# First FFN phase: its own PSUM pool with single-bank tags in place of the two-bank tile, later pool swap, and rebalanced buffer counts for ada weights and down-projection outputs

A Trainium2 kernel in Tile, reviewed for correctness before it was run.

## The reference

~~~python
import math
import jax
import jax.numpy as jnp
from jax import lax
import numpy as np
D_MODEL = 1024
BATCH = 1
SEQ = 512
DEPTH = 1
CTX_LEN = 256
GRID_W = 64
EPS = 1e-6
N_MOD = 9
D_FF = 2816
GLA_HEADS = 4
GLA_DK = D_MODEL // 8
GLA_DV = D_MODEL // 4
GLA_RANK = 16
GLA_TAU = 16.0
GLA_CHUNK = 64
DIFF_HEADS = 8
DIFF_DH = D_MODEL // 16
Q_BLOCK = 128
ROPE_BASE = 10000.0
GLA_QK = GLA_HEADS * GLA_DK
GLA_V = GLA_HEADS * GLA_DV
DIFF_QK = DIFF_HEADS * 2 * DIFF_DH
DIFF_V = DIFF_HEADS * 2 * DIFF_DH
IN_SPLITS = (GLA_QK, GLA_QK, GLA_V, GLA_V, 2 * GLA_RANK, DIFF_QK, DIFF_QK, DIFF_V, 2 * D_MODEL)
IN_COLS = 2 * GLA_QK + 2 * GLA_V + 2 * GLA_RANK + 2 * DIFF_QK + DIFF_V + 2 * D_MODEL
kernel_name = 'hybrid_gla_diffattn_macaron_dit'
def _rmsnorm(x, g):
    xf = x.astype(jnp.float32)
    y = xf * lax.rsqrt(jnp.mean(xf * xf, axis=-1, keepdims=True) + EPS)
    return (y * g.astype(jnp.float32)).astype(x.dtype)
def _modnorm(h, g, shift, scale):
    return _rmsnorm(h, g) * (1.0 + scale) + shift
def _swiglu(h, w1, w3, w2):
    return (jax.nn.silu(h @ w1) * (h @ w3)) @ w2
def _split_cols(p):
    idx = np.cumsum(IN_SPLITS)[:-1].tolist()
    return jnp.split(p, idx, axis=-1)
def _axial_rope(t, row, col):
    half = DIFF_DH // 2
    quarter = half // 2
    inv = ROPE_BASE ** (-np.arange(quarter, dtype=np.float32) / quarter)
    def rot(u, pos):
        ang = pos.astype(jnp.float32)[:, None] * inv[None, :]
        cos = jnp.cos(ang)[None, :, None, None, :].astype(u.dtype)
        sin = jnp.sin(ang)[None, :, None, None, :].astype(u.dtype)
        u1, u2 = u[..., :quarter], u[..., quarter:]
        return jnp.concatenate([u1 * cos - u2 * sin, u2 * cos + u1 * sin], axis=-1)
    return jnp.concatenate([rot(t[..., :half], row), rot(t[..., half:], col)], axis=-1)
def _gla_scan(q, k, v, logf, s0):
    b_, L, h, _ = q.shape
    dv = v.shape[-1]
    n = L // GLA_CHUNK
    def chunks(t):
        return t.astype(jnp.float32).reshape(b_, n, GLA_CHUNK, h, t.shape[-1]).transpose(1, 0, 3, 2, 4)
    tril = jnp.tril(jnp.ones((GLA_CHUNK, GLA_CHUNK), dtype=bool))[:, :, None]
    def step(state, inp):
        qc, kc, vc, gc = inp
        cum = jnp.cumsum(gc, axis=2)
        o_inter = jnp.einsum('bhtd,bhde->bhte', qc * jnp.exp(cum), state)
        rel = jnp.where(tril, cum[:, :, :, None, :] - cum[:, :, None, :, :], -jnp.inf)
        attn = jnp.einsum('bhtd,bhsd,bhtsd->bhts', qc, kc, jnp.exp(rel))
        o_intra = jnp.einsum('bhts,bhse->bhte', attn, vc)
        last = cum[:, :, -1:, :]
        new_state = (jnp.exp(last[:, :, 0, :])[..., None] * state
                     + jnp.einsum('bhsd,bhse->bhde', kc * jnp.exp(last - cum), vc))
        return new_state, o_inter + o_intra
    state, o = lax.scan(step, s0, (chunks(q), chunks(k), chunks(v), chunks(logf)))
    o = o.transpose(1, 0, 3, 2, 4).reshape(b_, L, h, dv)
    return o, state
def _gla_direction(q, k, v, lr, w2, bias, s0, reverse):
    logf = jax.nn.log_sigmoid((lr @ w2 + bias).astype(jnp.float32)) / GLA_TAU
    logf = logf.reshape(q.shape)
    if reverse:
        q, k, v, logf = jnp.flip(q, 1), jnp.flip(k, 1), jnp.flip(v, 1), jnp.flip(logf, 1)
    o, s = _gla_scan(q, k, v, logf, s0)
    if reverse:
        o = jnp.flip(o, 1)
    return o.astype(v.dtype), s
def _gla_heads(q, k, v, L):
    b_ = q.shape[0]
    return (q.reshape(b_, L, GLA_HEADS, GLA_DK) * (GLA_DK ** -0.5),
            k.reshape(b_, L, GLA_HEADS, GLA_DK),
            v.reshape(b_, L, GLA_HEADS, GLA_DV))
def _gla_head_out(o, gate, norm_g, w_branch):
    b_, L = o.shape[:2]
    y = _rmsnorm(o, norm_g.reshape(GLA_HEADS, GLA_DV)).reshape(b_, L, GLA_V)
    return (y * jax.nn.silu(gate)) @ w_branch
def _diff_block(q, k, v, lam):
    s = jnp.einsum('bqhcd,bkhcd->bhcqk', q, k).astype(jnp.float32) * (DIFF_DH ** -0.5)
    p = jax.nn.softmax(s, axis=-1)
    a = p[:, :, 0] - lam * p[:, :, 1]
    return jnp.einsum('bhqk,bkhe->bqhe', a.astype(v.dtype), v)
def _diff_latent(q, k, v, lam):
    b_, L = q.shape[:2]
    nb = L // Q_BLOCK
    qb = q.reshape((b_, nb, Q_BLOCK) + q.shape[2:]).swapaxes(0, 1)
    o = lax.map(lambda qq: _diff_block(qq, k, v, lam), qb)
    return o.swapaxes(0, 1).reshape((b_, L) + o.shape[3:])
def _diff_head_out(o, norm_g, lam_init, w_branch):
    b_, L = o.shape[:2]
    y = _rmsnorm(o, norm_g.reshape(DIFF_HEADS, 2 * DIFF_DH)).reshape(b_, L, DIFF_V)
    return (y * (1.0 - lam_init)) @ w_branch
def setup_inputs(seed: int = 0) -> dict:
    key = jax.random.key(seed)
    ks = jax.random.split(key, 30)
    f32 = jnp.float32
    def nrm(k, shape, scale):
        return jax.random.normal(k, shape, f32) * scale
    def gain(k, shape):
        return 1.0 + 0.02 * jax.random.normal(k, shape, f32)
    L = DEPTH
    return {
        'x': nrm(ks[0], (BATCH, SEQ, D_MODEL), 1.0),
        'c': nrm(ks[1], (BATCH, D_MODEL), 1.0),
        'ctx': nrm(ks[2], (BATCH, CTX_LEN, D_MODEL), 1.0),
        'c_ctx': nrm(ks[3], (D_MODEL,), 1.0),
        'w_ada': nrm(ks[4], (L, D_MODEL, N_MOD * D_MODEL), 0.5 * D_MODEL ** -0.5),
        'b_ada': nrm(ks[5], (L, N_MOD * D_MODEL), 0.02),
        'ffn1_norm': gain(ks[6], (L, D_MODEL)),
        'ffn1_w1': nrm(ks[7], (L, D_MODEL, D_FF), D_MODEL ** -0.5),
        'ffn1_w3': nrm(ks[8], (L, D_MODEL, D_FF), D_MODEL ** -0.5),
        'ffn1_w2': nrm(ks[9], (L, D_FF, D_MODEL), D_FF ** -0.5),
        'mix_norm': gain(ks[10], (L, D_MODEL)),
        'w_in': nrm(ks[11], (L, D_MODEL, IN_COLS), D_MODEL ** -0.5),
        'gla_gate_w2': nrm(ks[12], (L, 2, GLA_RANK, GLA_QK), GLA_RANK ** -0.5),
        'gla_gate_b': nrm(ks[13], (L, 2, GLA_QK), 0.1),
        'gla_out_norm': gain(ks[14], (L, GLA_V)),
        'diff_lambda': nrm(ks[15], (L, 4, DIFF_DH), 0.1),
        'diff_out_norm': gain(ks[16], (L, DIFF_V)),
        'w_branch_gla': nrm(ks[17], (L, GLA_V, D_MODEL), GLA_V ** -0.5),
        'w_branch_diff': nrm(ks[18], (L, DIFF_V, D_MODEL), DIFF_V ** -0.5),
        'w_out': nrm(ks[19], (L, D_MODEL, D_MODEL), D_MODEL ** -0.5),
        'ffn2_norm': gain(ks[20], (L, D_MODEL)),
        'ffn2_w1': nrm(ks[21], (L, D_MODEL, D_FF), D_MODEL ** -0.5),
        'ffn2_w3': nrm(ks[22], (L, D_MODEL, D_FF), D_MODEL ** -0.5),
        'ffn2_w2': nrm(ks[23], (L, D_FF, D_MODEL), D_FF ** -0.5),
        'final_norm': gain(ks[24], (D_MODEL,)),
    }
def reference(x, c, ctx, c_ctx, w_ada, b_ada, ffn1_norm, ffn1_w1, ffn1_w3, ffn1_w2, mix_norm, w_in,
              gla_gate_w2, gla_gate_b, gla_out_norm, diff_lambda, diff_out_norm, w_branch_gla,
              w_branch_diff, w_out, ffn2_norm, ffn2_w1, ffn2_w3, ffn2_w2, final_norm):
    b_, seq, _ = x.shape
    n_ctx = ctx.shape[1]
    rows = seq // GRID_W
    t = jnp.arange(rows * GRID_W, dtype=jnp.int32)
    t_row, t_col = t // GRID_W, t % GRID_W
    s0 = jnp.zeros((b_, GLA_HEADS, GLA_DK, GLA_DV), jnp.float32)
    xl, xc = x, ctx
    for i in range(DEPTH):
        last = i == DEPTH - 1
        lam_init = 0.8 - 0.6 * math.exp(-0.3 * i)
        ml = jnp.split((jax.nn.silu(c) @ w_ada[i] + b_ada[i])[:, None, :], N_MOD, axis=-1)
        mc = jnp.split((jax.nn.silu(c_ctx) @ w_ada[i] + b_ada[i])[None, None, :], N_MOD, axis=-1)
        xl = xl + 0.5 * ml[2] * _swiglu(_modnorm(xl, ffn1_norm[i], ml[0], ml[1]), ffn1_w1[i], ffn1_w3[i], ffn1_w2[i])
        xc = xc + 0.5 * mc[2] * _swiglu(_modnorm(xc, ffn1_norm[i], mc[0], mc[1]), ffn1_w1[i], ffn1_w3[i], ffn1_w2[i])
        gq_l, gk_l, gv_l, gg_l, lr_l, dq_l, dk_l, dv_l, mg_l = _split_cols(
            _modnorm(xl, mix_norm[i], ml[3], ml[4]) @ w_in[i])
        gq_c, gk_c, gv_c, gg_c, lr_c, dq_c, dk_c, dv_c, mg_c = _split_cols(
            _modnorm(xc, mix_norm[i], mc[3], mc[4]) @ w_in[i])
        gq_c, gk_c, gv_c = _gla_heads(gq_c, gk_c, gv_c, n_ctx)
        gq_l, gk_l, gv_l = _gla_heads(gq_l, gk_l, gv_l, seq)
        oc_f, sc_f = _gla_direction(gq_c, gk_c, gv_c, lr_c[..., :GLA_RANK], gla_gate_w2[i, 0], gla_gate_b[i, 0], s0, False)
        oc_b, sc_b = _gla_direction(gq_c, gk_c, gv_c, lr_c[..., GLA_RANK:], gla_gate_w2[i, 1], gla_gate_b[i, 1], s0, True)
        ol_f, _ = _gla_direction(gq_l, gk_l, gv_l, lr_l[..., :GLA_RANK], gla_gate_w2[i, 0], gla_gate_b[i, 0], sc_f, False)
        ol_b, _ = _gla_direction(gq_l, gk_l, gv_l, lr_l[..., GLA_RANK:], gla_gate_w2[i, 1], gla_gate_b[i, 1], sc_b, True)
        y_gla_l = _gla_head_out(ol_f + ol_b, gg_l, gla_out_norm[i], w_branch_gla[i])
        lam = (jnp.exp(jnp.sum(diff_lambda[i, 0] * diff_lambda[i, 1]))
               - jnp.exp(jnp.sum(diff_lambda[i, 2] * diff_lambda[i, 3])) + lam_init)
        dq_l = _axial_rope(dq_l.reshape(b_, seq, DIFF_HEADS, 2, DIFF_DH), t_row, t_col)
        dk_l = _axial_rope(dk_l.reshape(b_, seq, DIFF_HEADS, 2, DIFF_DH), t_row, t_col)
        dv_l = dv_l.reshape(b_, seq, DIFF_HEADS, 2 * DIFF_DH)
        dk_c = dk_c.reshape(b_, n_ctx, DIFF_HEADS, 2, DIFF_DH)
        dv_c = dv_c.reshape(b_, n_ctx, DIFF_HEADS, 2 * DIFF_DH)
        k_all = jnp.concatenate([dk_c, dk_l], axis=1)
        v_all = jnp.concatenate([dv_c, dv_l], axis=1)
        y_diff_l = _diff_head_out(_diff_latent(dq_l, k_all, v_all, lam), diff_out_norm[i], lam_init, w_branch_diff[i])
        ga_l, gb_l = jnp.split(jax.nn.sigmoid(mg_l), 2, axis=-1)
        xl = xl + ml[5] * ((ga_l * y_gla_l + gb_l * y_diff_l) @ w_out[i])
        if not last:
            y_gla_c = _gla_head_out(oc_f + oc_b, gg_c, gla_out_norm[i], w_branch_gla[i])
            od_c = _diff_block(dq_c.reshape(b_, n_ctx, DIFF_HEADS, 2, DIFF_DH), dk_c, dv_c, lam)
            y_diff_c = _diff_head_out(od_c, diff_out_norm[i], lam_init, w_branch_diff[i])
            ga_c, gb_c = jnp.split(jax.nn.sigmoid(mg_c), 2, axis=-1)
            xc = xc + mc[5] * ((ga_c * y_gla_c + gb_c * y_diff_c) @ w_out[i])
            xc = xc + 0.5 * mc[8] * _swiglu(_modnorm(xc, ffn2_norm[i], mc[6], mc[7]), ffn2_w1[i], ffn2_w3[i], ffn2_w2[i])
        xl = xl + 0.5 * ml[8] * _swiglu(_modnorm(xl, ffn2_norm[i], ml[6], ml[7]), ffn2_w1[i], ffn2_w3[i], ffn2_w2[i])
    return _rmsnorm(xl, final_norm)
_drawn_inputs = setup_inputs
def setup_inputs(seed=0):
    import zlib
    import numpy as np
    out = dict(_drawn_inputs(seed))
    spreads = {}
    factors = {'ffn1_norm': 8.0,
     'mix_norm': 8.0,
     'gla_gate_w2': 2.75,
     'gla_gate_b': 8.0,
     'gla_out_norm': 25.507,
     'diff_lambda': 4.778,
     'diff_out_norm': 64.0,
     'ffn2_norm': 33.562,
     'final_norm': 8.032}
    for name, (base, spread) in spreads.items():
        noise = np.random.default_rng([zlib.crc32(name.encode()), seed]).standard_normal(out[name].shape)
        drawn = base * np.exp(spread * noise) if base else spread * noise
        out[name] = jnp.asarray(drawn.astype(out[name].dtype))
    for name, factor in factors.items():
        out[name] = (out[name] * factor).astype(out[name].dtype)
    return out
~~~

## The kernel before

This version passed the check below.

Parts that the change does not touch are left out, as marked.

~~~python
import math
from contextlib import ExitStack
import numpy as np
import concourse.bass as bass
import concourse.tile as tile
from concourse import mybir
from concourse.masks import make_identity
F32 = mybir.dt.float32
F32R = mybir.dt.float32r
I32 = mybir.dt.int32
U8 = mybir.dt.uint8
AF = mybir.ActivationFunctionType
ALU = mybir.AluOpType
AX = mybir.AxisListType
PSUM = bass.MemoryType.PSUM
DRAM = bass.MemoryType.DRAM
P = 128
D = 1024
KT = D // P
TL = 512
TC = 256
T = TL + TC
FF = 2816
NF = FF // P
CHUNKS = [(0, 6), (6, 6), (12, 5), (17, 5)]
CHUNKS1 = [(0, 2)] + [(f, 4) for f in range(2, NF, 4)]
TH, LH, CH = T // 2, TL // 2, TC // 2
EPS = 1e-6
GH = 4
DH = 8
NL = 7
CK = 128
NCK = TL // CK
CW = CK + 1
PW = NCK * CW + TC + 1
C0 = NCK * CW
WPRI = 30
RB, WB = 2, 3
NH = 5
HN = TL // 2
HF = [(0, HN), (HN, HN)]
LAM_INIT = 0.8 - 0.6 * math.exp(-0.3 * 0)
V_BADA = 0
V_FFN1 = 72
V_MIX = 80
V_FFN2 = 88
V_FIN = 96
V_GLA = 104
V_DIFF = 112
V_GB = 120
VW = 128
def layer(tc, a, out, dump=None, stop=None):
    nc = tc.nc
    V, S, G, PE, SY = nc.vector, nc.scalar, nc.gpsimd, nc.tensor, nc.sync
    es = ExitStack()
    def pool(name, bufs=1, **kw):
        return es.enter_context(tc.tile_pool(name=name, bufs=bufs, **kw))
    cst = pool("cst")
    wp = pool("wp")
    hp = pool("hp")
    ps = pool("ps", space=PSUM)
    dr = pool("dr", space=DRAM)
    def big(nm):
        return ps.tile([P, 1024], F32, tag="big", name=nm, bufs=2)
    def sm(nm):
        return ps.tile([P, 512], F32, tag="sm", name=nm, bufs=2)
    def gm(nm):
        return ps.tile([P, 512], F32, tag="gm", name=nm, bufs=2)
    uid = [0]
    def u(s):
        uid[0] += 1
        return f"{s}{uid[0]}"
    def dbg(name, ap):
        if dump is not None and name in dump:
            SY.dma_start(dump[name], ap)
    ident = cst.tile([P, P], F32, name="ident")
    make_identity(nc, ident)
    ones = cst.tile([P, P], F32, name="ones")
    V.memset(ones, 1.0)
    vec = cst.tile([P, VW], F32, name="vec")
    SY.dma_start(vec, a["vecs"])
    mods = cst.tile([P, 72, 2], F32, name="mods")
    modA = cst.tile([P, 5, KT], F32, name="modA")
    loaded = [None]
    def wload(src, w=1024, eng=None, hold=None):
        pl, n, wt = (*hold, w) if hold else (wp, WB, 1024)
        raw = wp.tile([P, 1024], F32, tag="raw", name=u("raw"), bufs=RB)
        hi = pl.tile([P, wt], F32R, tag="whi", name=u("whi"), bufs=n)
        lo = pl.tile([P, wt], F32R, tag="wlo", name=u("wlo"), bufs=n)
# ... lines 90 to 94 left out
        return hi, lo
    def mm3(out_, wh, wl, xh, xlo, first, last):
        PE.matmul(out_, wl, xh, start=first, stop=False)
        PE.matmul(out_, wh, xlo, start=False, stop=False)
        return PE.matmul(out_, wh, xh, start=False, stop=last).ins
    def ada_dot(pool_, junk, sc, j, which):
        w = pool_.tile([P, D], F32, tag="adaw", name=u("adaw"), bufs=3)
        SY.dma_start(w, a["ada"][j - 16])
        for i in which:
            jk = junk()
            V.scalar_tensor_tensor(jk, w, 1.0, sc[:, i, :], op0=ALU.mult, op1=ALU.mult,
                                   accum_out=mods[:, j, i:i + 1])
    def ada_bias(m0, m1, which):
# ... lines 108 to 115 left out
    def newton(pool_, y, v, shp, tag):
        t = pool_.tile(shp, F32, tag=tag + "t", name=u("nt"))
# ... lines 118 to 123 left out
    class Rms:
        def __init__(self, pool_, n):
            self.p, self.n, self.c = pool_, n, 0
            self.acc = pool_.tile([P, n], F32, tag="acc", name=u("acc"), bufs=2)
        def square(self):
# ... lines 129 to 131 left out
            self.sq = self.p.tile([P, self.n], F32, tag="sq", name=u("sq"), bufs=2)
# ... lines 133 to 146 left out
        def scale(self, start=None):
            nt = self.n // P
            pv = sm(u("pv"))
            with tc.issue_after(start) if start else ExitStack():
                for t in range(nt):
                    for i, q in enumerate((self.acc, self.sq)):
                        PE.matmul(pv[:, t:t + 1], q[:, t * P:(t + 1) * P], ones[:, 0:1], start=i == 0, stop=i == 1)
            v = self.p.tile([P, nt], F32, tag="rv", name=u("v"), bufs=2)
            y = self.p.tile([P, nt], F32, tag="ry", name=u("y"), bufs=2)
# ... lines 156 to 158 left out
        def finish(self, R, start=None, after=None):
            if not callable(R):
                R = lambda t, R=R: R[:, t * P:(t + 1) * P]
            nt = self.n // P
            y = self.scale(start)
            with tc.issue_after(after()) if after else ExitStack():
                for t in range(nt):
                    dg = self.p.tile([P, P], F32, tag="dg", name=u("dg"), bufs=3)
# ... lines 167 to 169 left out
    def mod_h(pool_, x_, R, k, m, i, ai, hh, hl):
        n = x_.shape[-1]
        h = pool_.tile([P, n], F32, tag="h", name=u("h"), bufs=2)
# ... lines 173 to 183 left out
    def lat_parts():
        return [hp.tile([P, KT, TL], F32R, tag=t, name=u(t)) for t in ("hH", "hL")]
    def new_h():
        return Parts(lat_parts(), hp.tile([P, 2, KT, TC], F32R, tag="hC", name=u("hC")))
# ... lines 188 to 197 left out
    class Ffn:
# ... lines 199 to 202 left out
        def psum(self):
            t = big(u("h13"))
            v = [t[:, :TL], t[:, TL:]]
            return v, [(lambda o0, n, q=q: q[:, o0:o0 + n]) for q in v]
        def up(self, f):
            pts, ds = self.psum()
            for i in range(2):
                w = wload(self.w13[f, i])
                for k in range(KT):
                    mm_k(ds[i], w, self.h, k, self.segs)
            self.act(f, pts)
        def act(self, f, pts):
            fp, parts = self.fp, [(0, self.tot)] if f < NF - 1 else HF
            s, g = [fp.tile([P, self.tot], F32, tag=t, name=u(t), bufs=2) for t in ("s", "g")]
            gh, gl = [fp.tile([P, self.tot], F32R, tag=t, name=u(t), bufs=8) for t in ("gh", "gl")]
            for o0, n in parts:
                sl = slice(o0, o0 + n)
                S.activation(s[:, sl], pts[0][:, sl], AF.Silu)
            for o0, n in parts:
                sl = slice(o0, o0 + n)
                self.mark = V.tensor_tensor(g[:, sl], s[:, sl], pts[1][:, sl], op=ALU.mult).ins
                S.activation(gh[:, sl], g[:, sl], AF.Copy)
                V.tensor_tensor(gl[:, sl], g[:, sl], gh[:, sl].bitcast(F32), op=ALU.subtract)
# ... lines 226 to 229 left out
        def down(self, f0, nf, m, parts, w=None):
            wh, wl = w or self.down_w(f0, nf, m)
            for x_, o0, n, gt in parts:
                pt = gm(u("dn"))
                for j in range(nf):
                    ks = slice(j * P, (j + 1) * P)
# ... lines 236 to 253 left out
    gate = cst.tile([P, 4, KT], F32, name="gate")
    xs1, xt_es, ffn_es, sf_es = ExitStack(), ExitStack(), ExitStack(), ExitStack()
    bp1 = xt_es.enter_context(tc.tile_pool(name="bp1", bufs=1, side="right"))
    xT = xt_es.enter_context(tc.tile_pool(name="xtp", bufs=1, side="right")).tile([P, KT, 2, TH], F32, name="xT")
    sp0 = ffn_es.enter_context(tc.tile_pool(name="sp0", bufs=1))
    QN = 4 * TH
    homes = [hp.tile([P, KT * TL], F32R, tag=t, name=u(t)) for t in ("hH", "hL", "hC")]
    def quads(t):
        return [t[:, i * QN:(i + 1) * QN].rearrange("p (k n) -> p k n", k=4) for i in range(2)]
    B = {q: quads(t) for q, t in zip((0, 2, 3), homes)}
    B[1] = [pl.tile([P, 4, TH], F32R, tag="s", name=u("b1"), bufs=1) for pl in (sp0, bp1)]
    spare = [t[:, 2 * QN:] for t in homes]
    xs = dr.tile([P, KT, 2, TH], F32, name="xs")
    w13 = a["f1w13"]
    HT = [(0, TH), (TH, TH)]
    h1 = Parts(B)
    h1.at = lambda i, k, o0, n: B[k // 4 * 2 + o0 // TH][i][:, k % 4, :]
    def psum2():
        t = [big(u("h13")) for _ in range(2)]
        return t, [(lambda o0, n, q=q: q[:, o0 // TH * 512:o0 // TH * 512 + TH]) for q in t]
    with tc.tile_pool(name="st", bufs=1) as sp_:
        scT = sp_.tile([P, KT, 32], F32, name="scT")
        V.memset(scT, 0.0)
        SY.dma_start(scT[:, :, 0:2], a["cT"])
        for k in range(0, KT, 2):
            SY.dma_start(xT[:, k:k + 2], a["x"][:, k:k + 2])
        S.activation(scT[:, :, 0:2], scT[:, :, 0:2], AF.Silu)
        xlat, xctx = xT[:, :, :, :LH], xT[:, :, :, LH:]
        r1 = Rms(sp_, T)
        for k in range(KT):
            r1.add2(xlat[:, k], xctx[:, k])
        pts, ds = psum2()
        ws = []
        R = gm(u("R")), gm(u("R"))
        ars = {}
        def ada_sum(k):
            aw = sp_.tile([P, KT, 256], F32, tag="aw", name=u("aw"), bufs=5)
            SY.dma_start(aw, a["ada01"][k])
            if k == 0:
                ws.extend(wload(w13[0, i], eng=G) for i in range(2))
            pa = sm(u("pa"))
            for kk in range(KT):
                g = 32 * (kk % 4)
                mm = PE.matmul(pa[g:g + 32, :256], scT[:, kk, :], aw[:, kk, :], start=kk < 4, stop=kk >= 4,
                               tile_position=(0, g))
            ars[k] = sp_.tile([P, 256], F32, tag="ar", name=u("ar"), bufs=3)
            S.activation(ars[k], pa[:, :256], AF.Copy)
            return mm.ins
        def ada_mods(k):
            pm = sm(u("pm"))
            for q in range(2):
                PE.transpose(pm[:, q * P:(q + 1) * P], ars[k][:, q * P:(q + 1) * P], ident)
            mt = sp_.tile([P, 2, 2], F32, tag="mt", name=u("mt"), bufs=3)
# ... lines 307 to 317 left out
        def tok(k):
# ... lines 319 to 321 left out
            for t in range(2):
                hh, hl = (h1.at(i, k, t * TH, TH) for i in range(2))
                S.activation(hh, xT[:, k, t], AF.Copy)
                last = V.tensor_tensor(hl, xT[:, k, t], hh.bitcast(F32), op=ALU.subtract)
            return last.ins
        with tc.issue_after(r1.finish(lambda t: R[t // 4][:, (t % 4) * P:(t % 4 + 1) * P], after=ahead)):
            ada_mods(1)
            mark = ada_sum(2)
# ... lines 330 to 337 left out
                    if k + 3 < KT:
                        mark = ada_sum(k + 3)
    rg = ffn_es.enter_context(tc.tile_pool(name="ring", bufs=1))
    sf = sf_es.enter_context(tc.tile_pool(name="sf", bufs=1))
    def act_pair(f, pts):
        gh, gl = ring[f]
        s, p1, p3 = sums()[:, :T].rearrange("p (t n) -> p t n", t=2), *[q.rearrange("p (t n) -> p t n", t=2)[:, :, :TH] for q in pts]
        S.activation(s, p1, AF.Silu)
        V.tensor_tensor(s, s, p3, op=ALU.mult)
        S.activation(gh, s, AF.Copy)
        V.tensor_tensor(gl, s, gh.bitcast(F32), op=ALU.subtract)
    def sums():
        return sf.tile([P, D], F32, tag="Y", name=u("Y"), bufs=1)
    ring = {}
    def new_g(f):
        ring[f] = tuple(rg.tile([P, 2, TH], F32R, tag=t, name=u(t), bufs=4) for t in ("gh", "gl"))
    new_g(0)
    act_pair(0, pts)
    new_g(1)
    pts, ds = psum2()
    w1s = [wload(w13[1, i]) for i in range(2)]
    q_ = [xT[:, 4 * (q // 2):4 * (q // 2) + 4, q % 2, :] for q in range(4)]
    Tq = [[sf.tile([P, 4, TH], F32R, tag=f"T{q}{i}", name=u("T")) for i in range(2)] for q in range(4)]
# ... lines 361 to 366 left out
    with tc.issue_after(tdone):
# ... lines 368 to 374 left out
        split_q(2)
    act_pair(1, pts)
    xt_es.close()
    ada_es = ExitStack()
    adp = ada_es.enter_context(tc.tile_pool(name="adp", bufs=1, side="right"))
    sr = ada_es.enter_context(tc.tile_pool(name="sr", bufs=1, side="right"))
    sc = adp.tile([P, 2, D], F32, name="sc")
    SY.dma_start(sc[:, 0, :], a["c"].to_broadcast([P, D]))
    SY.dma_start(sc[:, 1, :], a["c_ctx"].to_broadcast([P, D]))
    S.activation(sc, sc, AF.Silu)
    pairs, ones_ = list(range(16, 40)), list(range(40, 72))
    def more_ada(n):
        while n > 0 and (pairs or ones_):
            both = bool(pairs)
            j = (pairs or ones_).pop(0)
            ada_dot(adp, sums, sc, j, (0, 1) if both else (0,))
            n -= 1 + both
            if j < 24:
                G.tensor_scalar(mods[:, j, :], mods[:, j, :], vec[:, V_BADA + j:V_BADA + j + 1], None, op0=ALU.add)
                G.tensor_scalar(gate[:, 0:2, j - 16], mods[:, j, :], 0.5, None, op0=ALU.mult)
    class Kept:
        def __init__(self, eng):
            self.eng = eng
        def __getattr__(self, name):
            f = getattr(self.eng, name)
            return lambda *x, **y: tc.keep_in_program_order(f(*x, **y))
    kV, kS, kPE = Kept(V), Kept(S), Kept(PE)
    l_, r_ = slice(0, 512), slice(512, 1024)
# ... lines 403 to 406 left out
    def ring_w(raw):
        return split_w(raw, *(wp.tile([P, 1024], F32R, tag=t, name=u(t), bufs=WB) for t in ("whi", "wlo")))
    class Unit:
        def __init__(self, p, i):
            self.p, self.i = p, i
        def load(self):
            p, i = self.p, self.i
            self.x = wp.tile([P, 1024], F32, tag="raw", name=u("raw"), bufs=RB)
            self.l = sf.tile([P, 1024], F32, tag="L", name=u("L"), bufs=2)
            self.a = sf.tile([P, 512], F32, tag="A", name=u("A"), bufs=2)
# ... lines 417 to 423 left out
        def split_y(self):
            x, a_, l, y = self.x, self.a, self.l, sums()
            kV.tensor_tensor(y[:, l_], x[:, l_], x[:, r_], op=ALU.add)
            kV.tensor_tensor(y[:, r_], x[:, l_], a_, op=ALU.add)
            kV.tensor_tensor(a_, y[:, l_], l[:, l_], op=ALU.add)
            self.Y = ring_w(y)
        def split_l(self):
            self.L = split_w(self.l, spare[1], spare[2])
        def split_a(self):
            self.S4 = split_w(self.a, spare[0][:, :512], spare[0][:, 512:])
        def psum(self):
            t = big(u("st"))
            self.pa, self.pf, self.pe = t[:, :TH], t[:, 512:512 + TH], sm(u("pe"))[:, :TH]
            if self.i == 0:
                ss[self.p] = sp0.tile([P, 4, TH], F32, tag="s", name=u("s"), bufs=1)
            self.s = ss[self.p]
        def prod(self, dst, w, c0, op, first=False):
            for k in range(4):
                ks = slice(c0 + k * P, c0 + (k + 1) * P)
# ... lines 443 to 447 left out
        def copy(self, tag):
            c = sr.tile([P, TH], F32, tag=tag, name=u(tag), bufs=1)
            kS.activation(c, self.pa, AF.Copy)
            return c
        def p1(self):
            self.prod(self.pa, self.X, 0, B[0], True)
            self.c1 = self.copy("c1")
        def p5(self):
            self.prod(self.pf, self.X, 512, Tq[0], True)
        def p6(self):
            self.prod(self.pa, self.Y, 0, Tq[3])
            self.c2 = self.copy("c2")
        def p7(self):
            self.prod(self.pa, self.Y, 512, Tq[1])
            self.c3 = self.copy("c3")
        def p2(self):
            self.prod(self.pe, self.L, 0, B[2], True)
        def p4(self):
            self.prod(self.pa, self.L, 512, Tq[2])
        def p3(self):
            self.prod(self.pf, self.S4, 0, B[3])
        def out(self, q):
            f, h, sq = 2 * self.p + q // 2, q % 2, self.s[:, q, :]
            c = None if q == 2 else getattr(self, ("c1", "c2", "", "c3")[q])
            add = self.pf if q else self.pe
            if self.i == 0:
                if c is not None:
                    kV.tensor_tensor(sq, c, add, op=ALU.add)
                kS.activation(sq, sq if c is not None else self.pa, AF.Silu, scale=1.0 if q < 2 else -1.0)
                return lambda: None
            if c is not None:
                kV.tensor_tensor(c, c, add, op=ALU.add)
            src = self.pa if c is None else c
            if q < 2:
                kV.tensor_tensor(sq, sq, src, op=ALU.mult)
# ... lines 483 to 487 left out
            kS.activation(gh, sq, AF.Copy)
            return lambda: kV.tensor_tensor(gl, sq, gh.bitcast(F32), op=ALU.subtract)
    ss = {}
    w2d = a["f1w2"]
# ... lines 492 to 494 left out
    LAT, CTX = (slice(0, LH), TL), (slice(LH, TH), TC)
    def down(f0, nf, w, c0, seg, pe=PE):
        (sl, n), (wh, wl) = seg, w
        pt = gm(u("dn"))
        o_ = halves(pt[:, :n])
        for j in range(nf):
            ks = slice(c0 + j * P, c0 + (j + 1) * P)
            gh, gl = (g[:, :, sl] for g in ring[f0 + j])
            for q, (w_, x_) in enumerate(((wl, gh), (wh, gl), (wh, gh))):
                pe.matmul(o_, w_[:, ks], x_, start=j == 0 and q == 0, stop=j == nf - 1 and q == 2)
        return o_
    class Down:
# ... lines 507 to 509 left out
        def load(self, m):
            f0 = CHUNKS1[self.c][0]
            raw = wp.tile([P, 1024], F32, tag="raw", name=u("raw"), bufs=RB)
# ... lines 513 to 518 left out
            m = self.m0 + j * self.mw
            if m in self.raw:
                self.w[m] = ring_w(self.raw[m])
        def add(self, j):
            m = self.m0 + j
            w = self.w[m - m % self.mw]
            y = sr.tile([P, 2, TH], F32, tag="yd", name=u("yd"), bufs=2)
            for i, seg in enumerate((LAT, CTX)):
                o_ = down(*CHUNKS1[self.c], w, m % self.mw * self.nf * P, seg, kPE)
                kS.activation(y[:, :, seg[0]], o_, AF.Copy, scale=gate[:, i, m:m + 1])
            G.dma_start(xs[:, m], y, accum_op=ALU.add)
    units = [Unit(p, i) for p in range(1, NF // 2) for i in range(2)]
    fill = {2 + i: (0, i) for i in range(2)}
# ... lines 532 to 537 left out
    for n, un in enumerate(units):
# ... lines 539 to 546 left out
        ada = [2] * 5 if dn else [4 if n == 1 else 0]
        un.p1()
        if dn:
            dn.split(0)
        elif nx:
            nx.split_x()
        un.p5()
        low = lambda: None
        if tail:
            tail.p4()
# ... lines 557 to 559 left out
        if tail:
            tail.p3()
            low = tail.out(1)
        un.split_a()
# ... lines 564 to 566 left out
        if dn:
# ... lines 568 to 586 left out
            un.out(2)()
            un.p3()
            un.out(1)()
            tail = None
# ... lines 591 to 600 left out
    tail.out(2)()
    tail.p3()
    tail.out(1)()
    assert not pairs and not ones_
    ada_bias(3, 5, (0, 1))
    ada_bias(5, 9, (0,))
    ada_es.close()
    sf_es.close()
    V.tensor_scalar(gate[:, 2, :], mods[:, 40:48, 0], 0.5, None, op0=ALU.mult)
    V.tensor_scalar(gate[:, 3, :], mods[:, 64:72, 0], 0.5, None, op0=ALU.mult)
    mod_scale(2, V_MIX, 4, 0)
    mod_scale(3, V_MIX, 4, 1)
    mod_scale(4, V_FFN2, 7, 0)
    if dump is not None and "mods" in dump:
        V.memset(mods[:, 40:, 1], 0.0)
    dbg("mods", mods)
    xp = xs1.enter_context(tc.tile_pool(name="xp", bufs=1, side="right"))
    xl = xp.tile([P, KT, TL], F32, name="xl")
    xc = xp.tile([P, KT, TC], F32, name="xc")
    n2_es = ExitStack()
    n2 = n2_es.enter_context(tc.tile_pool(name="n2", bufs=1, side="right"))
    rl, rc = Rms(n2, TL), Rms(n2, TC)
    dnw, held = ffn_es.enter_context(tc.tile_pool(name="dnw", bufs=1)), []
# ... lines 624 to 631 left out
    for m in range(KT):
# ... lines 633 to 635 left out
        rl.add(xl[:, m, :])
    R2 = big(u("R"))
    rl.finish(R2)
    hx = new_h()
# ... lines 640 to 645 left out
    dbg("c1", xc)
    ffn_es.close()
    if stop == "ffn1":
        n2_es.close()
        xs1.close()
        es.close()
        return
    xsp = dr.tile([P, KT, TL], F32, name="xsp")
    SY.dma_start(xsp, xl)
    mgd = dr.tile([16, P, TL], F32, name="mgd")
    def gemm_lat(blks, eng=None):
        ws = [wload(a["win"][b], eng=eng) for b in blks]
        pts = [gm(u("pl")) for _ in blks]
        for k in range(KT):
            for w, pt in zip(ws, pts):
                mm_k(lambda o0, n: pt[:, o0:o0 + n], w, hx, k, [(0, TL)])
        return pts
    def mgate(pool_, tag, j, eng=None):
        pt, = gemm_lat([49 + j], eng)
        t = pool_.tile([P, TL], F32, tag=tag, name=u("mg"), bufs=2)
        S.activation(t, pt, AF.Tanh, scale=0.5)
        SY.dma_start(mgd[j], t)
    yp_es = ExitStack()
    ydp = yp_es.enter_context(tc.tile_pool(name="ydp", bufs=1))
    yD = ydp.tile([P, DH, TL], F32, tag="y0", name="yD")
    def gemm_fm(blk):
        w = wload(a["win"][blk])
        pl = gm(u("pl"))
        pc = sm(u("pc"))
        for k in range(KT):
            mm_k(lambda o0, n: pl if o0 == 0 else pc[:, :n], w, hx, k, [(0, TL), (TL, TC)])
        return pl, pc
    def tm_items(blk, nt, consume):
        w = []
        def item(t2):
            if not w:
                w.extend(wload(a["win"][blk + i]) for i in range(2))
            pt = gm(u("ptm"))
            for t in (t2, t2 + 1):
                o_ = pt[:, (t - t2) * 256:(t - t2 + 1) * 256]
# ... lines 686 to 693 left out
            consume(t2, pt)
        return [lambda t2=t2: item(t2) for t2 in range(0, nt, 2)]
    def weave(gen, items):
        items = list(items)
# ... lines 698 to 702 left out
    nlam = cst.tile([P, 1], F32, name="nlam")
    with tc.tile_pool(name="lmp", bufs=1) as lp:
        dl = lp.tile([P, 4, 64], F32, name="dl")
        SY.dma_start(dl, a["dlam"].to_broadcast([P, 256]).rearrange("p (a b) -> p a b", a=4))
        lj = lp.tile([P, 2, 64], F32, name="lj")
        lam2 = lp.tile([P, 2], F32, name="lam2")
# ... lines 709 to 713 left out
    with tc.tile_pool(name="dqp", bufs=1) as dq:
        cs_t = dq.tile([P, 2, TL], F32, name="cs_t")
        SY.dma_start(cs_t, a["rope"])
        swap = list(range(16, 32)) + list(range(16))
        def rope(src, dst, scale):
            sw = dq.tile([P, TL], F32, tag="sw", name=u("sw"), bufs=1)
            t1 = dq.tile([P, TL], F32, tag="t1", name=u("t1"), bufs=2)
# ... lines 721 to 726 left out
        def diff_q(pl):
            qh = dq.tile([P, TL], F32R, tag="qh", name=u("qh"), bufs=1)
            QQ = dq.tile([P, 2, 2, TL], F32R, tag="QQ", name=u("QQ"), bufs=3)
# ... lines 730 to 738 left out
        def diff_k(blk):
            pl, pc = gemm_fm(blk)
            kr = dp.tile([P, T], F32, tag="kr", name=u("kr"), bufs=1)
            kh = dp.tile([P, T], F32R, tag="kh", name=u("kh"), bufs=1)
            KK = dp.tile([P, 2, T], F32R, tag="KK", name=u("KK"), bufs=3)
# ... lines 744 to 752 left out
        def diff_items(un, st):
# ... lines 754 to 758 left out
            def fv0():
                st["v"] = tuple(dp.tile([P, 6, 256], F32R, tag=t, name=u(t), bufs=2) for t in ("vh", "vl"))
            def ev(t2, pt):
# ... lines 762 to 764 left out
                V.tensor_tensor(vl[:, t2:t2 + 2, :], p2, vh[:, t2:t2 + 2, :].bitcast(F32), op=ALU.subtract)
            r = [lambda: fq(0), lambda: fk(0)]
            tm = tm_items(b0 + 4, 6, ev)
            r += [lambda: (fv0(), tm[0]())] + tm[1:]
            return r + [lambda: fq(1), lambda: fk(1)]
        def attend(un, st):
            vh, vl = st["v"]
            def score(i):
                QQ = st[f"q{i // 4}"]
                KK = st[f"k{i // 4}"]
                qs = slice((i % 4) * P, (i % 4 + 1) * P)
                e = dp.tile([P, 2, T], F32, tag="e", name=u("e"), bufs=2)
                st4 = dp.tile([P, 6], F32, tag="st4", name=u("st4"), bufs=4)
                for c in range(2):
                    sp = big(u("S"))
                    for q in (1, 0):
                        for n0, n1 in ((0, TL), (TL, T)):
# ... lines 782 to 792 left out
            def flip(i, e):
                if i % 2 == 0:
                    aT[i // 2] = tuple(dp.tile([P, 6, 256], F32R, tag=t, name=u(t), bufs=1) for t in ("ah", "al"))
                ah, al = aT[i // 2]
                tp = big(u("aT"))
                for j in range(6):
                    PE.transpose(tp[:, j * P:(j + 1) * P], e[:, 0, j * P:(j + 1) * P], ident)
# ... lines 800 to 803 left out
            def value(i2):
                ah, al = aT[i2]
                hh, half = i2 // 2, i2 % 2
                op = sm(u("o"))
                es_ = slice(hh * P, (hh + 1) * P)
                for j in range(6):
# ... lines 810 to 823 left out
            value(3)
        df_es = ExitStack()
        st = {}
        for hh, pl in enumerate(gemm_lat([0, 1], G)):
# ... lines 828 to 832 left out
        for k in range(KT):
            mod_h(n2, xc[:, k, :], Rc, k, 3, 1, 3, *[hx.at(q, k, TL, TC) for q in range(2)])
        n2_es.close()
        xs1.close()
        dp = df_es.enter_context(tc.tile_pool(name="dfp", bufs=1))
        its = diff_items(0, st)
# ... lines 839 to 844 left out
        vD = cst.tile([P, DH, 4], F32, name="vD")
        def head_sums(un):
            pv = sm(u("pvd"))
            for hd in (2 * un, 2 * un + 1):
                sq = dq.tile([P, TL], F32, tag="t1", name=u("sqd"), bufs=2)
# ... lines 850 to 853 left out
            V.tensor_scalar(vD[:, 2 * un:2 * un + 2, :], pv[:, :8].rearrange("p (h t) -> p h t", h=2), 1.0 / 128, EPS,
                            op0=ALU.mult, op1=ALU.add)
        its = [lambda j=j: mgate(dq, "t1", j) for j in range(2, 10)]
        for un in range(3):
            its.insert(2 + 2 * un, lambda un=un: (its_mg.pop(0)(), head_sums(un)))
        its_mg = [its.pop(k) for k in (7, 5, 3)]
        weave(attend(3, st), its)
        head_sums(3)
        df_es.close()
    dbg("oD", yD)
    ygp = yp_es.enter_context(tc.tile_pool(name="ygp", bufs=1))
    yG = ygp.tile([P, KT, TL], F32, tag="y1", name="yG")
    gc_es = ExitStack()
    gcp = gc_es.enter_context(tc.tile_pool(name="gcp", bufs=1))
    msk = gcp.tile([P, NL, P], U8, name="msk")
    gG = gcp.tile([P, KT], F32, name="gG")
    V.tensor_scalar(gG, vec[:, V_GLA:V_GLA + KT], 0.5, None, op0=ALU.mult)
    pres = gcp.tile([P, GH, 2, PW], F32, name="pres")
    def lat(ap):
        return ap[:, :C0].rearrange("p (c t) -> p c t", t=CW)
    gi = gc_es.enter_context(tc.tile_pool(name="gip", bufs=1))
# ... lines 875 to 879 left out
    def branch(br, j, th, yhl):
        z = bs["z"][:, j, :]
        SY.dma_start(th, mgd[br * 8 + j])
        w = wload(a["wbr"][br * 8 + j])
        pt = gm(u("pb"))
        for k in range(KT):
            mm_k(lambda o0, n: pt[:, o0:o0 + n], w, yhl, k, [(0, TL)])
        if br == 1:
            V.scalar_tensor_tensor(z, th, 1.0, pt, op0=ALU.add, op1=ALU.mult)
        else:
# ... lines 890 to 892 left out
            V.tensor_tensor(zl[:, j, :], z, zh[:, j, :].bitcast(F32), op=ALU.subtract)
    lr_es = ExitStack()
    lp = lr_es.enter_context(tc.tile_pool(name="lrp", bufs=1, side="right"))
    selb_ = gi.tile([P, 8, P], F32, tag="sg", name="selb_", bufs=2)[0:8]
    SY.dma_start(selb_, a["selb"])
    selb = gi.tile([P, 12, P], F32R, tag="v", name="selb", bufs=2)[0:8]
# ... lines 899 to 904 left out
    yr = lp.tile([P, DH, 4], F32, name="yr")
    newton(lp, yr, vD, [P, DH, 4], "nd")
    ry = sm(u("ry"))
    for t in range(4):
        PE.transpose(ry[0:8, t * P:(t + 1) * P], yr[:, :, t], ident)
    rh = gi.tile([P, TL], F32R, tag="y", name="ryh", bufs=1)[0:8, :]
    rl_ = gi.tile([P, T], F32R, tag="k", name="ryl", bufs=2)[0:8, :TL]
    S.activation(rh, ry[0:8, :], AF.Copy)
    V.tensor_tensor(rl_, ry[0:8, :], rh.bitcast(F32), op=ALU.subtract)
    gD = lp.tile([P, DH], F32, name="gD")
    V.tensor_scalar(gD, vec[:, V_DIFF:V_DIFF + DH], 1.0 - LAM_INIT, None, op0=ALU.mult)
    def head_norm(hd):
        R = sm(u("Rd"))
# ... lines 918 to 920 left out
    w2h = lp.tile([P, 1024], F32R, name="w2h")
    S.activation(w2h, w2f, AF.Copy)
    V.tensor_tensor(w2h[64:128, :], w2f[64:128, :], w2h[64:128, :].bitcast(F32), op=ALU.subtract)
    lrs = lp.tile([P, T], F32R, name="lrs")
# ... lines 925 to 932 left out
    def gate_exp(hd):
        for d in range(2):
            z = big(u("z"))
            wsl = slice(d * 512 + hd * P, d * 512 + (hd + 1) * P)
            PE.matmul(z[:, :TL], w2h[:, wsl], lrs[:, :TL], start=True, stop=True)
            PE.matmul(z[:, TL:T], w2h[:, wsl], lrs[:, TL:], start=True, stop=True)
            gb = vec[:, V_GB + d * 4 + hd:V_GB + d * 4 + hd + 1]
            ab = abs_[hd, d] = lp.tile([P, T], F32, tag="ab", name=u("ab"), bufs=8)
# ... lines 941 to 955 left out
    def gla_items(hd):
        b0 = 24 + hd * 6
        st = {}
        def fq():
            st["q"] = gi.tile([P, TL], F32, tag="q", name=u("q"), bufs=2)
            S.activation(st["q"], gemm_lat([b0])[0], AF.Copy, scale=float(128 ** -0.5))
        def fk():
            k = st["k"] = gi.tile([P, T], F32, tag="k", name=u("k"), bufs=2)
# ... lines 964 to 966 left out
        def alloc():
            st["v"] = gi.tile([P, 6, 256], F32, tag="v", name=u("v"), bufs=2)
        def alloc2():
            st["sg"] = gi.tile([P, 4, 256], F32, tag="sg", name=u("sg"), bufs=2)
        def ev(t2, pt):
            S.activation(st["v"][:, t2:t2 + 2, :], pt.rearrange("p (a b) -> p a b", a=2), AF.Copy)
        def eg(t2, pt):
            p2 = pt.rearrange("p (a b) -> p a b", a=2)
            th = gi.tile([P, 2, 256], F32, tag="y", name=u("th"), bufs=1)
            S.activation(th, p2, AF.Tanh, scale=0.5)
            V.scalar_tensor_tensor(st["sg"][:, t2:t2 + 2, :], th, 1.0, p2, op0=ALU.add, op1=ALU.mult)
        tv, tg = tm_items(b0 + 2, 6, ev), tm_items(b0 + 4, 4, eg)
        return st, [fq, fk, lambda: (alloc(), tv[0]()), *tv[1:], lambda: (alloc2(), tg[0]()), *tg[1:]]
    st, its = gla_items(0)
    for hd in range(GH):
# ... lines 982 to 997 left out
    its[GH + 2]()
    lr_es.close()
    with tc.tile_pool(name="glp", bufs=1) as gp:
        IT = 1.0 / 16.0
        def gla_core(hd, st, tail):
            q, k, v, sg = (st[n] for n in ('q', 'k', 'v', 'sg'))
            pf, pb = pres[:, hd, 0, :], pres[:, hd, 1, :]
            lf, lb = lat(pf), lat(pb)
            c4 = lambda ap: ap.rearrange("p (c t) -> p c t", t=CK)
            qi = gp.tile([P, 2, TL], F32, tag="qi", name=u("qi"), bufs=1)
            ki = gp.tile([P, 2, T], F32, tag="ki", name=u("ki"), bufs=1)
            dec = gp.tile([P, 2, NCK], F32, tag="dec", name=u("dec"), bufs=2)
            bc = lambda ap: ap.to_broadcast([P, NCK, CK])
            V.tensor_tensor(c4(ki[:, 0, :TL]), bc(lf[:, :, CK:CW]), lf[:, :, 1:], op=ALU.subtract)
            V.tensor_tensor(ki[:, 0, TL:], pf[:, PW - 1:PW].to_broadcast([P, TC]), pf[:, C0 + 1:], op=ALU.subtract)
            V.tensor_tensor(c4(qi[:, 1, :]), bc(lb[:, :, CK:CW]), lb[:, :, :CK], op=ALU.subtract)
            S.activation(ki[:, 0, :], ki[:, 0, :], AF.Exp, scale=IT)
# ... lines 1015 to 1022 left out
            stt = gp.tile([P, 2, NCK, 256], F32, tag="stt", name=u("stt"), bufs=1)
            kts = {}
            def keys(d):
                order = list(range(NCK)) if d == 0 else list(range(NCK - 1, -1, -1))
                kt = kts[d] = gp.tile([P, 5, P], F32, tag="kt", name=u("kt"), bufs=1)
                tp = big(u("kt"))
                for i, c0 in enumerate([TL, TL + P] + [ch * P for ch in order[:-1]]):
                    PE.transpose(tp[:, i * P:(i + 1) * P], ki[:, d, c0:c0 + P], ident)
                S.activation(kt, tp[:, :640].rearrange("p (a b) -> p a b", a=5), AF.Copy)
            def states(d):
                order = list(range(NCK)) if d == 0 else list(range(NCK - 1, -1, -1))
                kt = kts[d]
                sps = [sm(u("sp")) for _ in range(2)]
                sp = [t[:, h * 256:(h + 1) * 256] for t in sps for h in range(2)]
                for i in range(2):
# ... lines 1038 to 1045 left out
            def factors(hf):
                hs = slice(hf * 256, hf * 256 + 256)
                eq = gp.tile([P, NL, 256], F32, tag="eq", name=u("eq"), bufs=1)
                ek = gp.tile([P, NL, 256], F32, tag="ek", name=u("ek"), bufs=1)
# ... lines 1050 to 1068 left out
            def scores(hf):
                eq, ek = ee[hf]
                am = ams[hf] = gp.tile([P, 2, P], F32, tag="am", name=u("am"), bufs=1)
                for l0 in (-1, 3):
                    pt = big(u("pa")).rearrange("p (l c t) -> p l c t", l=4, c=2)
                    for l in range(l0, l0 + 4):
                        for c in range(2):
# ... lines 1076 to 1087 left out
            def outs(hf):
                am = ams[hf]
                op = sm(u("go")).rearrange("p (c t) -> p c t", c=2)
                y = ys[hf] = gi.tile([P, 2, 256], F32, tag="y", name=u("y"), bufs=1)
                ss = gp.tile([P, 2], F32, tag="ss", name=u("ss"), bufs=2)
                vv = gp.tile([P, 2], F32, tag="vv", name=u("vv"), bufs=2)
                rr = gp.tile([P, 2], F32, tag="rr", name=u("rr"), bufs=2)
# ... lines 1095 to 1108 left out
            def flips(hf):
                y = ys[hf]
                hs = slice(hf * 256, hf * 256 + 256)
                tp = sm(u("yt"))
                for et in range(2):
                    for c in range(2):
# ... lines 1115 to 1138 left out
            yield
            tail[:] = [lambda: flips(1)]
        tail = []
        for hd in range(GH):
            if hd < GH - 1:
                nst, its = gla_items(hd + 1)
            else:
                its = [lambda j=j: mgate(gi, "q", j) for j in range(10, 16)]
                its.insert(3, lambda: None)
                th3 = pres.rearrange("p h d t -> p (h d t)")[:, :3 * TL].rearrange("p (a t) -> p a t", a=3)
                def start():
                    bs["y"] = Parts(lat_parts())
                    bs["z"] = hp.tile([P, KT, TL], F32, tag="hC", name="z")
                    split(bs["y"].lat, yD)
                its += [start, *[lambda j=j: branch(1, j, th3[:, j % 3, :], bs["y"]) for j in range(KT)]]
            core = gla_core(hd, st, tail)
            if hd == 0:
# ... lines 1156 to 1159 left out
        tail[0]()
    gc_es.close()
    dbg("yG", yG)
    if stop == "gla":
# ... lines 1164 to 1167 left out
    xp = xs2.enter_context(tc.tile_pool(name="xp2", bufs=1, side="right"))
    xl = xp.tile([P, KT, TL], F32, name="xl2")
    SY.dma_start(xl, xsp)
    n3 = xs2.enter_context(tc.tile_pool(name="n3", bufs=1, side="right"))
    wop = yp_es.enter_context(tc.tile_pool(name="wop", bufs=1))
    with tc.tile_pool(name="brp", bufs=1, side="right") as bp:
        yhl = [bp.tile([P, KT, TL], F32R, name=n) for n in ("yh", "yl")]
        split(yhl, yG)
        zh = ydp.tile([P, KT, TL], F32R, tag="y0", name="zh")
        zl = ygp.tile([P, KT, TL], F32R, tag="y1", name="zl")
        wo = []
        for j in range(KT):
            if j % 2 == 0:
                wo.append(wload(a["wout"][j // 2], hold=(wop, KT // 2)))
            branch(0, j, bp.tile([P, TL], F32, tag="mg", name=u("mgl"), bufs=2), Parts(yhl))
    hx = Parts(lat_parts())
    w0 = hp.tile([P, 2, 2, D], F32R, tag="hC", name="w0")
# ... lines 1185 to 1198 left out
    def norm3(h, start, after):
        o0, n = HF[h]
        R = sm(u("R3"))
# ... lines 1202 to 1211 left out
    for m in range(KT):
        w_out(0, m)
        if m in (4, 6):
            i = m // 2 - 2
            raw = wp.tile([P, 1024], F32, tag="raw", name=u("raw"), bufs=RB)
# ... lines 1217 to 1230 left out
    with tc.tile_pool(name="ffn2", bufs=1) as fp:
# ... lines 1232 to 1239 left out
        xg = hp.tile([P, KT, TL], F32, tag="hH", name="xg")
        for o0, n in HF:
# ... lines 1242 to 1249 left out
            if o0:
# ... lines 1251 to 1258 left out
                for t, pt in enumerate(tok):
                    for hs in (slice(0, D // 2), slice(D // 2, D)):
                        o = fp.tile([P, D // 2], F32, tag="ft", name=u("ft"), bufs=4)
# ... lines 1262 to 1267 left out
            R = sm(u("Rf"))
            rf.finish(R)
            for k in range(0, KT, 2):
                o = fp.tile([P, 2, n], F32, tag="fo", name=u("fo"), bufs=4)
# ... lines 1272 to 1282 left out
def arrange(inp):
# ... lines 1284 to 1328 left out
    r["rope"] = np.stack([np.tile(cos, (2, 1)), np.tile(sin, (2, 1))], axis=1)
# ... lines 1330 to 1337 left out
def kernel(**inputs):
# ... lines 1339 to 1342 left out
    aps = {k: nc.dram_tensor(k, v.shape, mybir.dt.from_np(v.dtype), kind="ExternalInput").ap()
           for k, v in arrays.items()}
    out = nc.dram_tensor("out", (2, HN * D), F32, kind="ExternalOutput").ap()
# ... lines 1346 to 1351 left out
~~~

## The change

The first FFN held each unit's two accumulators `pa` and `pf` in one two-bank `big` tile, so neither bank came free until both were finished. This version gives that phase a PSUM pool `ps1` with separate one-bank tags `ba` and `bf`. It closes that pool when the phase ends and opens the old layout (`big`, `sm`, `gm`) for the rest of the kernel. One `adaw` buffer is given up to pay for a third `yd` buffer, so more down-projection results can be on their way to the accumulating DMA.

~~~diff
--- before.py
+++ after.py
@@ -57,16 +57,17 @@
         return es.enter_context(tc.tile_pool(name=name, bufs=bufs, **kw))
     cst = pool("cst")
     wp = pool("wp")
     hp = pool("hp")
-    ps = pool("ps", space=PSUM)
+    ps_es = ExitStack()
+    psb = [ps_es.enter_context(tc.tile_pool(name="ps1", bufs=1, space=PSUM))]
     dr = pool("dr", space=DRAM)
     def big(nm):
-        return ps.tile([P, 1024], F32, tag="big", name=nm, bufs=2)
+        return psb[0].tile([P, 1024], F32, tag="big", name=nm, bufs=2)
     def sm(nm):
-        return ps.tile([P, 512], F32, tag="sm", name=nm, bufs=2)
+        return psb[0].tile([P, 512], F32, tag="sm", name=nm, bufs=2)
     def gm(nm):
-        return ps.tile([P, 512], F32, tag="gm", name=nm, bufs=2)
+        return psb[0].tile([P, 512], F32, tag="gm", name=nm, bufs=2)
     uid = [0]
     def u(s):
         uid[0] += 1
         return f"{s}{uid[0]}"
@@ -97,9 +98,9 @@
         PE.matmul(out_, wl, xh, start=first, stop=False)
         PE.matmul(out_, wh, xlo, start=False, stop=False)
         return PE.matmul(out_, wh, xh, start=False, stop=last).ins
     def ada_dot(pool_, junk, sc, j, which):
-        w = pool_.tile([P, D], F32, tag="adaw", name=u("adaw"), bufs=3)
+        w = pool_.tile([P, D], F32, tag="adaw", name=u("adaw"), bufs=2)
         SY.dma_start(w, a["ada"][j - 16])
         for i in which:
             jk = junk()
             V.scalar_tensor_tensor(jk, w, 1.0, sc[:, i, :], op0=ALU.mult, op1=ALU.mult,
@@ -267,11 +268,13 @@
     w13 = a["f1w13"]
     HT = [(0, TH), (TH, TH)]
     h1 = Parts(B)
     h1.at = lambda i, k, o0, n: B[k // 4 * 2 + o0 // TH][i][:, k % 4, :]
+    def bank(tag):
+        return psb[0].tile([P, 512], F32, tag=tag, name=u(tag), bufs=2)[:, :TH]
     def psum2():
-        t = [big(u("h13")) for _ in range(2)]
-        return t, [(lambda o0, n, q=q: q[:, o0 // TH * 512:o0 // TH * 512 + TH]) for q in t]
+        t = [[bank(tag) for tag in ("ba", "bf")] for _ in range(2)]
+        return t, [(lambda o0, n, q=q: q[o0 // TH]) for q in t]
     with tc.tile_pool(name="st", bufs=1) as sp_:
         scT = sp_.tile([P, KT, 32], F32, name="scT")
         V.memset(scT, 0.0)
         SY.dma_start(scT[:, :, 0:2], a["cT"])
@@ -340,11 +343,12 @@
     rg = ffn_es.enter_context(tc.tile_pool(name="ring", bufs=1))
     sf = sf_es.enter_context(tc.tile_pool(name="sf", bufs=1))
     def act_pair(f, pts):
         gh, gl = ring[f]
-        s, p1, p3 = sums()[:, :T].rearrange("p (t n) -> p t n", t=2), *[q.rearrange("p (t n) -> p t n", t=2)[:, :, :TH] for q in pts]
-        S.activation(s, p1, AF.Silu)
-        V.tensor_tensor(s, s, p3, op=ALU.mult)
+        s = sums()[:, :T].rearrange("p (t n) -> p t n", t=2)
+        for t in range(2):
+            S.activation(s[:, t], pts[0][t], AF.Silu)
+            V.tensor_tensor(s[:, t], s[:, t], pts[1][t], op=ALU.mult)
         S.activation(gh, s, AF.Copy)
         V.tensor_tensor(gl, s, gh.bitcast(F32), op=ALU.subtract)
     def sums():
         return sf.tile([P, D], F32, tag="Y", name=u("Y"), bufs=1)
@@ -431,10 +435,9 @@
             self.L = split_w(self.l, spare[1], spare[2])
         def split_a(self):
             self.S4 = split_w(self.a, spare[0][:, :512], spare[0][:, 512:])
         def psum(self):
-            t = big(u("st"))
-            self.pa, self.pf, self.pe = t[:, :TH], t[:, 512:512 + TH], sm(u("pe"))[:, :TH]
+            self.pa, self.pf, self.pe = bank("ba"), bank("bf"), sm(u("pe"))[:, :TH]
             if self.i == 0:
                 ss[self.p] = sp0.tile([P, 4, TH], F32, tag="s", name=u("s"), bufs=1)
             self.s = ss[self.p]
         def prod(self, dst, w, c0, op, first=False):
@@ -521,9 +524,9 @@
                 self.w[m] = ring_w(self.raw[m])
         def add(self, j):
             m = self.m0 + j
             w = self.w[m - m % self.mw]
-            y = sr.tile([P, 2, TH], F32, tag="yd", name=u("yd"), bufs=2)
+            y = sr.tile([P, 2, TH], F32, tag="yd", name=u("yd"), bufs=3)
             for i, seg in enumerate((LAT, CTX)):
                 o_ = down(*CHUNKS1[self.c], w, m % self.mw * self.nf * P, seg, kPE)
                 kS.activation(y[:, :, seg[0]], o_, AF.Copy, scale=gate[:, i, m:m + 1])
             G.dma_start(xs[:, m], y, accum_op=ALU.add)
@@ -605,8 +608,10 @@
     ada_bias(3, 5, (0, 1))
     ada_bias(5, 9, (0,))
     ada_es.close()
     sf_es.close()
+    ps_es.close()
+    psb[0] = pool("ps", space=PSUM)
     V.tensor_scalar(gate[:, 2, :], mods[:, 40:48, 0], 0.5, None, op0=ALU.mult)
     V.tensor_scalar(gate[:, 3, :], mods[:, 64:72, 0], 0.5, None, op0=ALU.mult)
     mod_scale(2, V_MIX, 4, 0)
     mod_scale(3, V_MIX, 4, 1)
~~~

## The check

The check is the build for the chip, then a run in the instruction-level simulator with its race detector on. The run must end, and the outputs must be finite and agree with the reference within bounds. The ways it can end:

A. it passes
B. a data race: two accesses to the same memory (SBUF, PSUM or DRAM) that nothing orders, a PSUM bank conflict among them
C. a semaphore race: a wait that different increments can meet, or an increment or clear that is not ordered with a wait and can change what the wait sees
D. deadlock or hang: instructions wait on each other for ever, whether the build finds the cycle, the simulator stops, or the run times out
E. NaN or inf turns up in an output or on the way
F. wrong values: finite, but they differ from the reference by more than the check allows
G. a read of memory that was never written or still holds another tile's data, or an access out of bounds
H. the build refuses the kernel: no space, an operand or instruction that the hardware rules do not allow, or a check of the builder such as low-precision accumulation
I. the chip stops the program with an error

## The review, before the run

**PSUM capacity.** The Trainium skill's PSUM page gives 8 banks of 2 KiB per partition.
- In `ps1`, `ba`, `bf`, `sm` and `gm` are each `[P, 512]` F32 with `bufs=2`, which makes 2+2+2+2 = 8 banks, exactly full.
- One surviving `big` call in this phase would add four banks and the build would refuse. The visible phase-1 users, `psum2` and `Unit.psum`, both move to `bank`. `Ffn.psum` and `R2 = big(u("R"))` come after the swap.
- After the swap, `big` 2×2, `sm` 2 and `gm` 2 again make 8. Nothing shown there calls `bank`.

**Pool swap.** `ps_es.close()` follows the final `tail.out(1)()`, so the last visible reads of `pa`, `pf` and `pe` are already traced.
- `big`, `sm` and `gm` look up `psb[0]` at each call. A `down` run later therefore takes its tile from the new pool, with no stale handle.
- `ps1` is the only open PSUM pool when it closes; `dr` is DRAM. Non-nested closing already exists here: `xt_es` closes right-side pools while `sp0`, `rg` and `sf` are open.
- New tiles over old banks wait on the old tiles' releases, as SBUF pools already do. Closing a PSUM pool mid-kernel is new in this file, so this gets the least trust, together with the unseen phase-1 lines.

**Slot counts and deadlock.** `psum2` takes `ba, bf, ba, bf`: two of each, where it took two `big` before.
- A unit takes one of each, where it took one `big`. `un` and `tail` overlap, so two are live against two slots.
- `p1` first writes `ba` and `p5` first writes `bf`, in the same unit order through `kPE`. Each bank is released no later than the old pair was, so the program order that fitted before still fits.
- The second `psum2` comes after `act_pair(0, pts)`, and unit 0 is traced after `act_pair(1, pts)`.

**`adaw` 3→2.** Each `ada_dot` loads one tile and consumes it in the same call, so one slot suffices in program order. Its junk uses `Y` with `bufs=1`, whose tiles are first written in code order. No cycle appears.

**`yd` 2→3.** Each `add` writes both segments of `y`, then issues one accumulating DMA into `xs[:, m]`. A third slot allows more DMAs to different `m`. Repeats of one `m` across chunks remain a tracked DRAM dependency.

**SBUF.** `adaw` loses 4096 B per partition and `yd` gains 2·384·4 = 3072 B. Both pools belong to `ada_es` on the right, so the footprint shrinks by 1 KiB.

**Accumulation bits.** The skill's PSUM page says a starting matmul clears written bits over its whole bank, in the quadrants it writes. `pa` and `pf` sat in different banks of `big` and still do, so `p5` starting `pf` cannot disturb the open `pa` group. `p6`, `p7` and `p4` still add onto bits set by `p1`.

**Bank conflicts.** Every tile fills a whole bank, so two tiles never share one. Within a tile, `copy` after `p1` and the later `p6` write are ordered by tile tracking, as before.

**Shapes.** `psum2` returns two lists of two `[P, TH]` views.
- `q[o0 // TH]` picks 0 or 1 for `HT`, as the old column formula did.
- In `act_pair`, `s[:, t]`, `pts[0][t]` and `pts[1][t]` are all `[P, 384]`. Both halves are written before the full-width `Copy` reads `s`.
- Each multiply has one PSUM input and one SBUF input, which is legal.

**Uninitialised reads.** The views stop at `:TH`, and columns 384–511 are never read through them.

**Numerics.** The same products are formed in the same accumulation order. Only the SiLU and multiply are split by half, so values do not change.

Chances: A 0.91, B 0.015, C 0.005, D 0.02, E 0.005, F 0.01, G 0.01, H 0.02, I 0.005.
Forecast: A.

## The result

The version passed the check. It also gave the right result on a Trainium2 chip.

## Which parts matter

Each of these was run through the same check:

- the change without its part at lines 101 to 101 (from `w = pool_.tile([P, D], F32, tag="adaw", name=u("adaw"), bufs=3)`) of the kernel before: was refused by the build ("ValueError: Not enough space for pool "sr" with 13.5 kb per partition, max_allocated=0 in MemoryType.SB. There was 11.34375 kb per partition left /   Pool allocated at kernel.py:384 /   line 1352, in kernel: layer(tc, aps, out)")
- the change without its part at lines 525 to 609 (from `y = sr.tile([P, 2, TH], F32, tag="yd", name=u("yd"), bufs=2)`) of the kernel before: was refused by the build ("FailWithoutRetryException: tile pool 'ps1' is still open when its TileContext ends; release it before the context ends (for a tc.tile(), call free() on the tile) /   line 1349, in kernel: with tile.TileContext(nc) as tc:")

## Why

**SBUF on the right side.** `sr` holds `c1`, `c2` and `c3` at `[P, TH]` and the `yd` tiles at `[P, 2, TH]`, with `TH` = 384. That is 3·1.5 KiB plus 3·3 KiB, or 13.5 KiB per partition, the figure in the refusal: "Not enough space for pool "sr" with 13.5 kb per partition". With `adaw` kept at three buffers only 11.34375 KiB was left.
One `[P, D]` F32 tile is 4 KiB, so `bufs=2` leaves 15.34375 KiB and about 1.84 KiB to spare. The old `yd` depth of two needed 10.5 KiB and fitted beside three `adaw` tiles. The third `yd` buffer is therefore what makes the `adaw` cut necessary.

**The life of `ps1`.** This pool is entered on `ps_es`, not on `es`. No other stack closes it, so `ps_es.close()` is the only visible release.
The run without lines 525 to 609 lost the swap together with the `yd` change, and the build reported "tile pool 'ps1' is still open when its TileContext ends". Opening the pool on a new stack and forgetting to close it is refused this way.

**PSUM space.** `ps1` has `ba`, `bf`, `sm` and `gm`, two one-bank buffers each: 8 banks. The later `ps` has `big` at 2·2 banks, `sm` 2 and `gm` 2: also 8.
A `big` call left in the first phase would bring `ps1` to 12 banks, which PSUM does not have. That was not run, and the second ablation does not settle how it would be refused. With the swap missing, the later `big` calls went into `ps1`, yet the message printed names the open pool and not space.

**Slots and order.** `psum2` takes two `ba` and two `bf`, all four banks. Its second call stands after `act_pair(0, pts)`, which holds the last visible reads of the first set.
`Unit.psum` takes one of each, so `un` and `tail` fill two against two. Each tag still serves the same sequence of users as `big` did in the lines shown, while `pa` and `pf` can now be released separately.
A single buffer for `ba` or `bf` would leave `psum2` needing two live tiles of a tag with one slot. Not run.

**Accumulation groups.** `copy` reads `pa` between `p1` and `p6`, and `p6` adds onto it, so the written bits of `pa` must survive. `p5` starts `pf` meanwhile.
By the Trainium skill's PSUM page a starting matmul clears the bits of its whole bank in the quadrants it writes. `ba` and `bf` tiles are each `[P, 512]` F32, a full bank, so the start of `pf` leaves `pa` alone.

**Views.** `q[o0 // TH]` gives 0 or 1 for the offsets in `HT`. `act_pair` writes `s[:, 0]` and `s[:, 1]` before the full-width `S.activation(gh, s, AF.Copy)`. The arithmetic per element is the same as before.

**Not settled.** The bodies of `prod` and the unit loop are partly left out, so the exact order of first writes cannot be counted line by line. The PSUM tag split was not run on its own, and no time is shown.

## On a chip

The version also gave the right result on a Trainium2 chip, so for that run nothing about values stays open. The check counts a PSUM bank conflict as a data race, and the run reported none. Whether the finer bank release saves time rests on nothing shown.

## The review in hindsight

The forecast of A was right. The deciding steps were the two counts of 8 banks and "`adaw` loses 4096 B per partition and `yd` gains 2·384·4 = 3072 B", which agrees with the refused run: 11.34375 KiB left against 13.5 KiB wanted, short by less than the 4 KiB that the `adaw` cut returns.

The review could have gone further by adding up `sr` itself: three `c` tiles at 1.5 KiB and three `yd` at 3 KiB give the tool's 13.5 KiB. The difference alone shows that the new layout fits because the old one did.

One statement stays untested: "One surviving `big` call in this phase would add four banks and the build would refuse." The bank sum is right, but no run shows that refusal. When the swap was left out, later `big` calls did land in `ps1`, and the printed error was the open pool.

Its place of least trust, the pool swap, is a part the build cannot do without, and it held.

## What to carry to other kernels

When a buffer count goes up in a nearly full memory, add up the whole pool and compare it with what is left; here one extra 3 KiB tile fitted only because a 4 KiB tile was given up elsewhere. When a pool is moved onto its own stack, find the line that closes it, since the build refuses a pool still open at the end of its context. When a PSUM pool is replaced mid-kernel, count the banks of both layouts and check that helpers look up the current pool at each call. When accumulators are split into separate tiles, check that open groups still sit in different banks.
